# Transformer block with delta-rule and sparse attention and a feed-forward stage

A Trainium2 kernel in Tile, and a series of changes to it. Each change is traced through the code, then its result is given.

The kernel multiplies in split form, a rounded F32R part plus its remainder, and writes projections, eight delta-rule heads and queries, keys and values to DRAM scratch. Sparse attention then runs 32 items, four groups of eight 128-query tiles, whose steps `at3` places at fractional times. For each item `peak` takes the smallest masked negated score, `weights` builds key-by-query scores in a `pT` bank and turns them into `P` with an exponential, and `values` accumulates `P` times `vv` into `O`, whose column 64 is the denominator that `join` inverts. The remaining output projections and the feed-forward stage follow. The framework derives semaphores and slot waits from the accesses of each tile.

## The inputs

The reference program's inputs, by name, type and shape:

~~~text
x: float32 [1, 1024, 1024]
norm_mix: float32 [1, 1024]
w_in: float32 [1, 1024, 8768]
dn_conv: float32 [1, 4, 3072]
dn_a_log: float32 [1, 8]
dn_dt_bias: float32 [1, 8]
dn_out_norm: float32 [1, 128]
nsa_q_norm: float32 [1, 64]
nsa_k_norm_cmp: float32 [1, 64]
nsa_k_norm_slc: float32 [1, 64]
nsa_k_norm_win: float32 [1, 64]
cmp_pos_k: float32 [1, 32, 64]
cmp_w1_k: float32 [1, 2048, 128]
cmp_w2_k: float32 [1, 128, 64]
cmp_pos_v: float32 [1, 32, 64]
cmp_w1_v: float32 [1, 2048, 128]
cmp_w2_v: float32 [1, 128, 64]
w_proj_dn: float32 [1, 1024, 1024]
w_proj_nsa: float32 [1, 1024, 1024]
w_out: float32 [1, 1024, 1024]
norm_mlp: float32 [1, 1024]
w_up: float32 [1, 1024, 4096]
w_down: float32 [1, 4096, 1024]
~~~

## The kernel

This version passes the check below. Parts that the changes do not touch are left out, as marked.

~~~python
from contextlib import ExitStack
from types import SimpleNamespace
import numpy as np
import concourse.bass as bass
import concourse.tile as tile
from concourse import mybir
from concourse._compat import with_exitstack
F32 = mybir.dt.float32
F32R = mybir.dt.float32r
BF16 = mybir.dt.bfloat16
AF = mybir.ActivationFunctionType
OP = mybir.AluOpType
AX = mybir.AxisListType
PSUM = bass.MemoryType.PSUM
DRAM = bass.MemoryType.DRAM
S = 1024
D = 1024
NT = 8
NDN = 8
NG = 4
NCMP = 63
DFF = 4096
EPS = 1e-6
BIG = 1e35
FLT_MIN = 1.17549435e-38
ASTR = 128 * 128 + 128
CH = 64
WB = 5
CONST = (("ident", "tri", "blk", "ones", "anyv"), ("m1", "m2", "l1", "l2"),
         ("msel", "mwin", "okm", "addm", "hot", "gsel", "edge", "mcmp"))
def slope(h):
    return float(np.float32(2.0 ** (-8.0 * (h + 1) / 16)))
def constants():
# ... lines 34 to 62 left out
    addm = np.where(forced, 1e9, np.where(j <= bt, 0.0, -1e30)).astype(f).reshape(128, 128)
    def far(pos):
        v = np.stack([-f(slope(h)) * (pos - 512).astype(f) for h in range(16)]).reshape(4, 4, -1)
        out = []
        for _ in range(3):
            hi = (v.view(np.uint32) & np.uint32(0xFFFFF000)).view(f)
            out.append(hi)
            v = v - hi
        return np.concatenate(out, 1)
# ... lines 72 to 92 left out
def prep(I):
    f = np.float32
    I = {k: np.asarray(v, dtype=f) for k, v in I.items()}
    con = np.ascontiguousarray
    def units(w, n):
        k, c = w.shape
        return con(w.reshape(k // 128, 128, n, c // n).transpose(2, 1, 0, 3))
# ... lines 100 to 125 left out
def body(ctx: ExitStack, tc: tile.TileContext, A, out):
    nc = tc.nc
    V, SC, GP, PE, SY = nc.vector, nc.scalar, nc.gpsimd, nc.tensor, nc.sync
    _, AT, _, _ = constants()
    PL, stacks = SimpleNamespace(), {}
    def pool(n, bufs=1, side="left", **kw):
        stacks[n] = ExitStack()
        setattr(PL, n, stacks[n].enter_context(tc.tile_pool(name=n, bufs=bufs, side=side, **kw)))
    def bank(n, bufs):
        pool(n, bufs, space=PSUM)
    def shut(*names):
        for n in names:
            stacks.pop(n).close()
    cp = ctx.enter_context(tc.tile_pool(name="consts", bufs=1))
    wp = ctx.enter_context(tc.tile_pool(name="wp", bufs=1))
    pool("cq")
    dr = ctx.enter_context(tc.tile_pool(name="scratch", bufs=1, space=DRAM))
    def f(ap):
        return ap.bitcast(F32) if ap.dtype == F32R else ap
    def act(o, i, fn=AF.Copy, **kw):
        return SC.activation(o, i, fn, **kw)
    def mm(o, l, r, start, stop):
        return PE.matmul(o, l, r, start=start, stop=stop, skip_group_check=True)
    def dup(ap, n):
        p = ap.shape[0]
        return ap.rearrange("p (n d) -> p n d", n=n).unsqueeze(2).to_broadcast([p, n, 2, 64])
    def split(src, hi, lo):
        act(hi, src)
        V.tensor_tensor(lo, src, f(hi), OP.subtract)
    def gemm(ps, ks):
        n = len(ks)
        for i, (lh, ll, rh, rl) in enumerate(ks):
            mm(ps, lh, rh, i == 0, False)
            mm(ps, lh, rl, False, False)
            mm(ps, ll, rh, False, i == n - 1)
    cst = {}
    def load_consts(pool, i):
        n = f"cst{i}"
        w = A[n].shape[1] if i < 2 else AT["mcmp"][1]
        cst[i] = pool.tile([128, (w + 63) // 64 * 64 if i == 2 else w], F32, name=n, bufs=1)[:, 0:w]
        SY.dma_start(cst[i], A[n][:, 0:w])
    def K(n):
        i, o, w = AT[n]
        return cst[i][:, o:o + w]
# ... lines 170 to 173 left out
    ctx.enter_context(tc.tile_pool(name="pad", bufs=1, side="right")).tile([128, 8], F32, name="pad")
# ... lines 175 to 178 left out
    sm_raw = PL.pa.tile([128, 8, 64], F32, name="smr")
    SY.dma_start(sm_raw, A["w_sm"])
    cols = cp.tile([128, A["cols"].shape[1]], F32, name="cols")
    SY.dma_start(cols, A["cols"])
    for half in range(2):
        for k in range(8):
            xs.append(PL.pa.tile([128, 512], F32, name=f"x{half}{k}"))
            SY.dma_start(xs[-1], A["x"][k, :, half * 512:(half + 1) * 512])
        if half == 0:
            load_consts(cp, 0)
            cp_raw = [wp.tile([128, 4, 128], F32, name="wr", bufs=3) for _ in range(2)]
# ... lines 190 to 192 left out
    rows = cp.tile([128, A["rows"].shape[1]], F32, name="rows")
    SY.dma_start(rows, A["rows"][0].partition_broadcast(128))
    mhalf = cp.tile([128, 64], F32, name="mhalf")
    GP.memset(mhalf, -0.5)
    def rsqrt(o, ss, scale, eps):
        n = ss.shape[1]
        V.tensor_scalar(o, ss, scale, eps, op0=OP.mult, op1=OP.add)
        GP.tensor_tensor(o, o, mhalf[:ss.shape[0], :n], OP.pow)
    def root_rows(sa, ps, tag, sb, r4, rd=None):
        p = ps.tile([128, 512], F32, name=tag)
# ... lines 203 to 205 left out
        d = sb.tile([128, 512], F32, name="rd" if rd is None else "tmp", bufs=rd or 1)
# ... lines 207 to 209 left out
        p = ps.tile([128, 512], F32, name=tag)
        mm(p, K("ones"), flat(d), True, True)
        return p
    gcd = dr.tile([8, 1024], F32, name="gcd")
    ond = dr.tile([8, 128, 1024], F32, name="ond")
    odd = dr.tile([8, 128, 1024], F32, name="odd")
    mxd = dr.tile([8, 128, 1024], F32, name="mxd")
    gtd = dr.tile([16, 128, 1024], F32, name="gtd")
    nsd = dr.tile([16, 128, 1024], F32, name="nsd")
    x1d = dr.tile([8, 128, 1024], F32, name="x1d")
    acd = dr.tile([16, 7, 128, 512], F32, name="acd")
    nvd = dr.tile([2, 1024, 256], F32, name="nvd")
    asc = [dr.tile([NT, ASTR], F32, name=f"asc{i}") for i in range(2)]
    xzs = [dr.tile([2, NT, ASTR], F32, name=f"xzs{i}") for i in range(2)]
    def parts(wr, w=128):
        wh = wp.tile([128, 4, w], F32R, name="wh", bufs=WB)
        wl = wp.tile([128, 4, w], F32R, name="wl", bufs=WB)
        act(wh, wr)
        V.tensor_tensor(wl, wr, f(wh), OP.subtract)
        return [(wh[:, k], wl[:, k]) for k in range(4)]
    def unit(src):
        ks = []
        for i in range(2):
            wr = wp.tile([128, 4, 128], F32, name="wr", bufs=3)
            SY.dma_start(wr, src[:, 4 * i:4 * i + 4])
            ks += parts(wr)
        return ks
    hh = PL.hp.tile([128, 8, S], F32R, name="hh")
    hl = PL.hp.tile([128, 8, S], F32R, name="hl")
    def proj(ps, ks, half):
        sl = slice(half * 512, (half + 1) * 512)
        gemm(ps, [(ks[k][0], ks[k][1], hh[:, k, sl], hl[:, k, sl]) for k in range(8)])
    HALF = [slice(0, 512), slice(512, 1024)]
    turn_g = [0]
    def gtile(w=512):
        turn_g[0] += 1
        if turn_g[0] % 2:
            return PL.gb.tile([128, w], F32, name="g") if hasattr(PL, "gb") else PL.pT.tile([128, w], F32, name="T")
        return PL.ga.tile([128, w], F32, name="g")
    def flat(ap):
        return ap.rearrange("p a b -> p (a b)")
    due = []
    def at(step, rank, fn, *args):
        due.append((step, rank, len(due), fn, args))
    sm = parts(sm_raw[:, 0:4], 64) + parts(sm_raw[:, 4:8], 64)
    rows_r = PL.hp.tile([128, 2, 512], F32, name="rr")
    col_r = PL.hp.tile([128, 64], F32, name="cr")[:, 0:8]
    def x_part(half, k):
        x = xs[8 * half + k]
        sl = HALF[half]
        act(hh[:, k, sl], x, AF.Copy, scale=cols[:, k:k + 1])
        V.scalar_tensor_tensor(hl[:, k, sl], x, cols[:, k:k + 1], f(hh[:, k, sl]), op0=OP.mult, op1=OP.subtract)
    def x_sums(half):
        sa = [PL.pa.tile([128, 512], F32, name=f"sa{i}") for i in range(2)]
        for k in range(8):
# ... lines 265 to 267 left out
            sq = PL.pa.tile([128, 512], F32, name="sq", bufs=4)
# ... lines 269 to 272 left out
    def x_root(half, sa):
        p = root_rows(sa, PL.ps, "s", PL.pa, col_r[:, 4 * half:4 * half + 4])
        act(rows_r[:, half], p)
    def small_out(half, ps):
        V.tensor_tensor(exT[:, HALF[half]], ps, rows_r[0:64, half], OP.mult)
    def by_block(ap):
        return ap.rearrange("p (b l) -> p b l", l=16)
# ... lines 280 to 287 left out
    CX = {}
    exT = PL.pb.tile([64, S], F32, name="exT")
    CX["x", 0] = PL.pb.tile([128, 2 * S], F32, name="cx")
# ... lines 291 to 303 left out
    p_sm, p_cp = [PL.pc.tile([128, 512], F32, name="c") for _ in range(2)]
# ... lines 305 to 310 left out
    gates = PL.cq.tile([128, NT, 48], F32, name="gates")
    gc = PL.cq.tile([128, 8, NT], F32, name="gc")
    eg = PL.cq.tile([128, 8, NT], F32, name="eg")
    ek = PL.cq.tile([128, 8, NT], F32, name="ek")
    beta = PL.cq.tile([128, 8, NT], F32, name="beta")
    hbeta = PL.cq.tile([128, 8, NT], F32, name="hbeta")
    beg = PL.cq.tile([128, 8, NT], F32, name="beg")
    def gating():
        pb = PL.pb
        ext = PL.pt.tile([128, NT, 64], F32, name="tp")
# ... lines 321 to 326 left out
        th = pb.tile([128, 8, NT], F32, name="th")
# ... lines 328 to 330 left out
        xa = pb.tile([128, 8, NT], F32, name="xa")
        V.tensor_tensor(xa, ext[:, :, 8:16].rearrange("p t h -> p h t"),
                        rows[:, 8:16].unsqueeze(2).to_broadcast([128, 8, NT]), OP.add)
        e = pb.tile([128, 8, NT], F32, name="e")
        V.scalar_tensor_tensor(e, xa, -1.0, xa, op0=OP.mult, op1=OP.max)
        act(e, e, AF.Exp, scale=-1.0)
        na = pb.tile([128, 8], F32, name="na")
        act(na, rows[:, 0:8], AF.Exp)
        V.tensor_scalar(na, na, -1.0, None, op0=OP.mult)
        s1 = pb.tile([128, 8, NT], F32, name="s1")
# ... lines 341 to 343 left out
        s2 = pb.tile([128, 8, NT], F32, name="th")
        V.tensor_tensor(s2, s1, s1, OP.mult)
        ln = pb.tile([128, 8, NT], F32, name="ln")
# ... lines 347 to 353 left out
        pg = PL.pc.tile([128, 64], F32, name="c")
        mm(pg, K("tri"), ln.rearrange("p h t -> p (h t)"), True, True)
        act(gc, pg.rearrange("p (h t) -> p h t", t=NT))
        pg = PL.pc.tile([128, 64], F32, name="c")
# ... lines 358 to 362 left out
        pg = PL.pc.tile([64, 128], F32, name="c")
        PE.transpose(pg, gc.rearrange("p h t -> p (h t)"), ident)
        gct = pb.tile([64, 128], F32, name="gct")
        act(gct, pg)
        SY.dma_start(gcd.rearrange("h (t k) -> (h t) k", k=128), gct)
    kcb = PL.cq.tile([128, NG, 128], F32, name="kcb")
    vcb = PL.cq.tile([128, NG, 128], F32, name="vcb")
    def cp_prep(u):
        CX["w", u] = unit(A["w_cp"][u])
    def cp_rows(u, half):
        if half == 0:
            CX["x", u] = PL.pb.tile([128, 2 * S], F32, name="cx")
        ps = gtile()
        proj(ps, CX["w", u], half)
        cp_out(u, half, ps)
    def cmp_load(v):
        pos = PL.pb.tile([128, 16], F32, name="pos", bufs=2)
        SY.dma_start(pos, A["cpos"][v])
        CX["pos", v] = pos
        CX["w2", v] = PL.pb.tile([128, 64], F32, name="w2", bufs=2)
        SY.dma_start(CX["w2", v], A["cw2"][v])
    def cmp_hidden(u, i):
        v = u // 2
        x = CX["x", u]
        w1 = wp.tile([128, 4, 128], F32, name="wr", bufs=3)
        SY.dma_start(w1, A["cw1"][v, i])
        if i == 0:
            CX["h", u] = PL.ps.tile([128, 2, NCMP], F32, name="s")
# ... lines 391 to 395 left out
        if u % 2 == 0:
            if i == 0:
                CX["pb", v] = PL.pb.tile([128, 4, 128], F32, name="pb")
            p = CX["pb", v]
            t_ = PL.pb.tile([128, 4, 128], F32, name="pt")
# ... lines 401 to 404 left out
    def cmp_act(u):
        pb = PL.pb
        bp = PL.pc.tile([128, 1], F32, name="c")
        for j in range(4):
            mm(bp, CX["pb", u][:, j, :], K("ones")[:, 0:1], j == 0, j == 3)
        bias = pb.tile([128, 1], F32, name="bias", bufs=2)
        V.tensor_copy(bias, bp)
        a = pb.tile([128, 2, 2, NCMP], F32, name="ga", bufs=1)
        for i in range(2):
            act(a[:, i], CX["h", 2 * u + i], AF.Identity, bias=bias)
        b = pb.tile([128, 2, 2, NCMP], F32, name="gb", bufs=1)
# ... lines 416 to 423 left out
    def cmp_out(u):
        pb = PL.pb
        pc = PL.pc.tile([128, 4, 64], F32, name="c")
# ... lines 427 to 434 left out
        kr = pb.tile([64, 4, 64], F32, name="ga")
        act(kr[:NCMP], pc[:NCMP], AF.Copy, scale=0.5)
        sq = pb.tile([64, 4, 64], F32, name="gb")
        V.tensor_tensor(sq[:NCMP], kr[:NCMP], kr[:NCMP], OP.mult)
        ss = pb.tile([64, 4], F32, name="kss")
        V.tensor_reduce(ss[:NCMP], sq[:NCMP], axis=AX.X, op=OP.add)
        rk = pb.tile([64, 4], F32, name="krk")
# ... lines 442 to 444 left out
        kcs = pb.tile([64, NG, 2, 64], F32, name="pt")
# ... lines 446 to 448 left out
    def cmp_keys():
        pt = PL.pc.tile([128, 4, 64], F32, name="c")
        for g in range(NG):
            PE.transpose(pt[:, g, :], CX["kcs"][:, g].rearrange("p a b -> p (a b)"), ident[:64, :64])
        GP.memset(kcb, 0.0)
        act(kcb[0:64, :, 0:64], pt[0:64])
        act(kcb[64:128, :, 64:128], pt[64:128])
# ... lines 456 to 475 left out
    zer = pd.tile([128, 1024], F32, name="gcB", bufs=1)
# ... lines 477 to 481 left out
    og = pd.tile([128, 1], F32, name="og", bufs=1)
    V.tensor_scalar(og, cols[:, 16:17], 0.5, None, op0=OP.mult)
    qcol = pd.tile([128, 1], F32, name="qcol", bufs=1)
    V.tensor_scalar(qcol, cols[:, 17:18], -0.125, None, op0=OP.mult)
    def b3(ap, n=128):
        return ap.unsqueeze(2).to_broadcast([128, 4, n])
    def bm(n):
        return K(n).unsqueeze(1).to_broadcast([128, 4, 64])
    def t4(name, bufs, n=128):
        return pd.tile([128, 4, n], F32, name=name, bufs=bufs)
    def t2(name, bufs):
        return PL.p2.tile([128, 4, 128], F32, name=name, bufs=bufs)
    zs = [pd.tile([128, 4, 128], F32, name=f"zs{i}", bufs=1) for i in range(2)]
# ... lines 495 to 498 left out
    qks = [pd.tile([128, 6, 64], F32, name=f"qk{i}", bufs=1) for i in range(3)]
# ... lines 500 to 502 left out
    def flip(src, pool="pt", name="tp"):
        pt = getattr(PL, pool).tile([128, 4, 128], F32, name=name)
        for i in range(4):
            PE.transpose(pt[:, i, :], src[:, i, :], ident)
        return pt
    def four(l, r):
        p = PL.ps.tile([128, 4, r.shape[2]], F32, name="s")
        for i in range(4):
            mm(p[:, i, :], l[:, i, :], r[:, i, :], True, True)
        return p
    def each(l, r):
        p = PL.ps.tile([128, 4, 64], F32, name="s")
        for i in range(4):
            for q in Q2:
                mm(p[q, i, :], l[q, i, :], r[q, i, :], True, True)
        return p
    def pairs(l, r):
        p = PL.ps.tile([128, 4, 64], F32, name="s")
        for i in range(4):
            for q in Q2:
                mm(p[q, i, :], l[:, i, q], r[:, i, q], True, True)
        return p
    def diag(ap):
        v = ap.rearrange("t c -> (t c)").rearrange("(b r) -> b r", r=16 * 128 + 16)
        return v[:, 0:2048].rearrange("b (i c) -> b i c", c=128)[:, :, 0:16]
    def dense(ap, sl):
        return ap[sl, 0:16384].rearrange("t (p c) -> p t c", p=128)
    def move(ap, sl, t, load):
        for q in Q2:
            d = dense(ap, sl)[q, :, q]
            SY.dma_start(t[q] if load else d, d if load else t[q])
    def head(h, s0):
        H = {}
        a_, xz = asc[h % 2], xzs[h % 2]
        S4 = [slice(0, 4), slice(4, 8)]
        def decay_rows():
            H["gcB"] = gcB = pd.tile([128, S], F32, name="gcB", bufs=1)
            SY.dma_start(gcB, gcd[h].partition_broadcast(128))
        def prep(s):
            H["w", s] = unit(A["w_dn"][h * 4 + s])
        def conv(s, half):
# ... lines 544 to 546 left out
            xp = pd.tile([128, 515], F32, name="xp", bufs=2)
# ... lines 548 to 563 left out
        def k_natural(half):
# ... lines 565 to 568 left out
            ss = pd.tile([128, 4], F32, name="ss", bufs=4)
# ... lines 570 to 609 left out
        def blocks():
            ab = pd.tile([64, 16, 16], F32, name="ab", bufs=1)
            SY.dma_start(ab, diag(a_))
            xi = pd.tile([64, 2, 16, 16], F32, name="xi", bufs=1)
            X = xi[:, 0]
            V.memset(X, 0.0)
            V.memset(X.rearrange("p a b -> p (a b)")[:, 0:256:17], 1.0)
            xt = pd.tile([64, 64], F32, name="xt", bufs=1)
# ... lines 618 to 630 left out
        def row_decay():
            gcB = H["gcB"]
            H["gl"] = gl = pd.tile([128, 16], F32, name="gl", bufs=2)
            act(gl, gcB[:, CH - 1::CH], AF.Exp)
            act(gcB, gcB, AF.Exp)
        def q_sums(half):
            sq = t4("tmp", 1)
            act(sq, H["ac", 0, half], AF.Square)
            ps = PL.pt.tile([128, 4], F32, name="tp")
            for i in range(4):
                for q, o in (Q2, Q2[::-1]):
                    mm(ps[o, i:i + 1], sq[:, i, q], K("ones")[:, 0:1], True, True)
            rq = pd.tile([128, 4], F32, name="rq", bufs=4)
            rsqrt(rq, ps, 1.0, 4 * EPS)
            V.tensor_scalar(rq, rq, float(np.float32(128.0 ** -0.5)), None, op0=OP.mult)
            H["rq", half] = rq
        def k_q(half):
# ... lines 648 to 650 left out
            w = pd.tile([128, 4, 256], F32, name="wq", bufs=2)
            GP.tensor_tensor(w[:, :, 64:192], ac, H["gcB"].rearrange("p (t c) -> p t c", c=128)[:, S4[half]],
                             OP.mult)
            H["wq", half] = w
        def v_natural(half):
            ps = flip(H.pop(("ac", 2, half)))
            v_ = t4("vb", 2)
            V.tensor_tensor(v_, ps, b3(hbeta[:, h, S4[half]]), OP.mult)
            H["vb", half] = v_
# ... lines 660 to 668 left out
        def inv_y(level, half):
            H["y", half] = y = t4("y", 2, 64)
            act(y, each(H["n", half][level], H["z", half]))
# ... lines 672 to 681 left out
        def u_w(half):
            z, vb = zs[half], H["vb", half]
            u = t2("u", 2)
            p = PL.ps.tile([128, 4, 128], F32, name="s")
            for i in range(4):
                for q in Q2:
                    mm(p[q, i, :], z[q, i, q], vb[q, i, :], True, True)
            act(u, p)
            H["u", half] = u
# ... lines 691 to 694 left out
        def chunk(c):
            half, i, q = c // 8, (c % 8) // 2, c % 2
            P_ = slice(64 * q, 64 * q + 64)
            Q_ = slice(64 - 64 * q, 128 - 64 * q)
# ... lines 699 to 702 left out
            ps = PL.pc.tile([128, 128], F32, name="c")
            if St is None:
                V.tensor_copy(vn[P_], u[P_, i, :])
            else:
                mm(ps, H["wq", half][:, i, q * 128:(q + 1) * 128], St, True, False)
                V.tensor_tensor(vn[P_], u[P_, i, :], ps[P_], OP.subtract)
            if c < 15:
                p2 = PL.pc.tile([128, 128], F32, name="c")
                mm(p2, H["ke", half][:, i, :], vn, True, True)
                H["S"] = Sn = PL.p2.tile([128, 128], F32, name="St", bufs=2)
                if St is None:
                    V.tensor_copy(Sn, p2)
                else:
                    V.scalar_tensor_tensor(Sn, St, H["gl"][:, c:c + 1], p2, op0=OP.mult, op1=OP.add)
            k = 64 * (i + q)
            mm(ps, H["qk", half].rearrange("p a b -> p (a b)")[:, k:k + 128], vn, St is None, True)
            act(o[Q_, i, :], ps[Q_], AF.Copy, scale=H["rq", half][Q_, i:i + 1])
        def out_norm(half):
# ... lines 721 to 723 left out
            ss = PL.p2.tile([128, 4], F32, name="oss", bufs=4)
            V.tensor_reduce(ss, sq, axis=AX.X, op=OP.add)
            rsqrt(ss, ss, 1.0 / 128, EPS)
            GP.tensor_tensor(o, o, b3(ss), OP.mult)
        def out_turn(half):
            pt = flip(H["o", half], "pc", "c")
# ... lines 730 to 763 left out
    def fill_rows(src, dst):
        w = {}
        def prep():
            w[0] = unit(src)
        def go(half):
            ps = gtile()
            proj(ps, w[0], half)
            x = PL.pf.tile([128, 512], F32, name="fx", bufs=2)
            V.tensor_tensor(x, ps, rows_r[:, half], OP.mult)
            act(x, x, AF.Tanh, scale=0.5)
            SY.dma_start(dst[:, half * 512:(half + 1) * 512], x)
        return prep, [lambda s, i=i: at(s, 1, go, i) for i in range(2)]
    def fill_nb(u):
        w, X = [], {}
        def prep():
            for kp in range(4):
                wr = wp.tile([128, 2, 256], F32, name="wr", bufs=3)
                SY.dma_start(wr, A["w_nb"][u, kp])
                wh = wp.tile([128, 2, 256], F32R, name="wh", bufs=WB)
                wl = wp.tile([128, 2, 256], F32R, name="wl", bufs=WB)
                split(wr, wh, wl)
                w.append((wh, wl))
        def go(t):
# ... lines 787 to 790 left out
            x = PL.p2.tile([128, 256], F32, name="nx", bufs=4)
# ... lines 792 to 797 left out
            ss = PL.p2.tile([128, 4], F32, name="fss", bufs=2)
            V.tensor_reduce(ss, sq.rearrange("p (a b) -> p a b", a=4), axis=AX.X, op=OP.add)
            rsqrt(ss, ss, 1.0 / 64, EPS)
            x4 = x.rearrange("p (a b) -> p a b", a=4)
            V.tensor_tensor(x4, x4, ss.unsqueeze(2).to_broadcast([128, 4, 64]), OP.mult)
            X[t] = x
        def turn(t):
            tk = slice(t * 128, (t + 1) * 128)
            x = X.pop(t)
            pt = PL.pt.tile([128, 2, 128], F32, name="tp")
            for i in range(2):
                PE.transpose(pt[:, i, :], x[:, i * 128:(i + 1) * 128], ident)
            o = PL.p2.tile([128, 2, 128], F32, name="fo", bufs=2)
# ... lines 811 to 816 left out
        def plan(s, j):
            for t in (2 * j, 2 * j + 1):
                at(s, 1, go, t)
                if u not in (2, 3):
                    at(s + 2, -0.5 + 0.1 * (t % 2), turn, t)
        return prep, [lambda s, j=j: plan(s, j) for j in range(4)]
# ... lines 823 to 825 left out
    for h in range(NDN):
        head(h, s)
        last = s
        s += 8
        fills = gts if h == 7 else nbs[6:] if h == 6 else [nbs[h], gts.pop(0)]
# ... lines 831 to 835 left out
    END, FULL = last + 24, last + 28
    def tail_b():
        shut("pb")
        pool("pf", side="right")
        pool("p2", side="right")
        for i in range(2):
            vns.append(PL.p2.tile([128, 128], F32, name=f"vn{i}", bufs=1))
            GP.memset(vns[i], 0.0)
    def tail_c():
        shut("pc", "ps", "pt", "gb", "pd", "p2")
        del PL.gb
        for n, b in (("S", 2), ("T", 2), ("m", 2), ("o", 1)):
            bank("p" + n, b)
        pool("pn")
    def tail_d():
        shut("pf", "hp")
        pool("pr", side="right")
# ... lines 853 to 855 left out
    msel = mwin = mcmp = okm = addm = hot = identb = capd = capw = maskb = gsel = far = QC = nsp = mts = O = None
    def sparse_setup():
        nonlocal msel, mwin, mcmp, okm, addm, hot, identb, capd, capw, maskb, gsel, far, QC, nsp, mts, O
        pn = PL.pn
        load_consts(pn, 2)
        msel, mwin = K("msel"), K("mwin")
        okm = K("okm").rearrange("p (t c) -> p t c", t=8)
        addm = K("addm").rearrange("p (t c) -> p t c", t=8)
        hot = K("hot").rearrange("p (r q) -> p r q", r=4)
        identb, capd, capw = [pn.tile([128, 128], BF16, name=f"cb{i}") for i in range(3)]
        V.tensor_copy(identb, K("ident"))
        for o, sign, base in ((capd, 1, 0), (capw, -1, -1)):
            GP.memset(o, 0.0)
            GP.affine_select(o, o, [[sign, 128]], OP.is_ge, 1e30, base=base, channel_multiplier=-sign)
        maskb = pn.tile([128, 8, 64], BF16, name="maskb")
        raw = pn.tile([128, 512], F32, name="junk", bufs=2)
        SY.dma_start(raw, A["cst2"][:, AT["mcmp"][1]:])
        V.tensor_copy(flat(maskb), raw)
        gsel = pn.tile([128, 64], F32R, name="gsel")[:, 0:NG]
        V.tensor_copy(gsel, K("gsel"))
        raw = pn.tile([128, 256], F32, name="junk", bufs=2)
        SY.dma_start(raw, A["kcc"])
        far = pn.tile([128, 256], F32R, name="far")
        V.tensor_copy(far, raw)
        QC = [[pn.tile([128, 4, 128], F32R, name=f"qc{i}{j}") for j in range(4)] for i in range(2)]
        for t in range(8):
            a = QC[t // 4][t % 4]
            V.tensor_copy(a[64:96], hot[64:96])
            V.tensor_copy(a[96:128].rearrange("p r (h c) -> p r h c", h=2), K("edge")[96:128, 2 * t:2 * t + 2]
                          .unsqueeze(1).unsqueeze(3).to_broadcast([32, 4, 2, 64]))
        nsp = [pn.tile([128, 80], F32, name=f"nsp{i}") for i in range(2)]
        for a in nsp:
            GP.memset(a, 0.0)
        mts = [pn.tile([128, 112], F32R, name=f"mts{i}") for i in range(2)]
        for a in mts:
            V.tensor_copy(a, nsp[0][:, 0:1].to_broadcast([128, 112]))
        O = PL.po.tile([128, 4, 128], F32, name="o")
    def keys(g):
        p = PL.pr if g % 2 else PL.pn
        ks = p.tile([128, 2, S], F32R, name="ks")
        kd = p.tile([128, 2, S], F32R, name="kd")
        vv = p.tile([128, NT, 2, 128], F32, name="vv")
        GP.memset(vv[:, :, :, 64:65], 1.0)
        kk[g] = ks, kd, vv
        keys_half(g, 0)
    def keys_half(g, c):
        ks, kd, _ = kk[g]
        sl = slice(c * 512, (c + 1) * 512)
        src = nsd[4 + g // 2:8:2, 64 * (g % 2):64 * (g % 2) + 64, sl].rearrange("b p t -> p b t")
        ra, rb = [PL.pn.tile([128, 2, 512], F32, name=n) for n in ("ra", "rb")]
# ... lines 906 to 908 left out
        SY.dma_start(rb[64:128], src)
        act(ks[:, :, sl], ra)
        act(kd[:, :, sl], rb)
        V.tensor_tensor(kd[0:64, :, sl], rb[0:64], f(kd[0:64, :, sl]), OP.subtract)
    def values_of(g):
        for br in range(2):
            SY.dma_start(kk[g][2][:, :, br, 0:64],
                         nvd[br, :, 64 * g:64 * g + 64].rearrange("(t p) c -> p t c", p=128))
    def queries(g, t):
        raw = PL.pn.tile([128, 4, 128], F32, name="qraw", bufs=3)
        src = nsd[8 + 2 * g:10 + 2 * g, :, t * 128:(t + 1) * 128].rearrange("a (r d) t -> d (a r) t", r=2)
        SY.dma_start(raw[0:64], src)
        SY.dma_start(raw[64:128], src)
        return raw
    def g2(ap):
        return ap.rearrange("p a b -> p (a b)")
    def at3(when, fn, *args):
        if when < 0:
            when = max(1.6 * when, 1e-3 * when - 4.9)
        at(FULL + 1 + when, 0.5, fn, *args)
    kk = {}
    def mtile(*shape):
        return PL.pm.tile(list(shape), F32, name="m")
    times, ends = [], []
    def finish_items():
        for e, join, turn_out, turn_store, br in ends:
            e = min([x for x in times if x >= e], default=e) + 1e-6
            at3(e + 0.08, join, br)
            if br:
                at3(e + 0.3, turn_out)
                at3(e + 0.4, turn_store)
    def item(i, g, t):
        X = {}
        adds = V if i == 31 else GP
        gt = gates[:, t, 12 * g:12 * g + 12].rearrange("p (r c) -> p r c", c=3)
        spans = []
# ... lines 945 to 947 left out
        def load():
            if t == 0:
                keys(g)
            X["qr"] = queries(g, t)
            X["qn"] = qn = PL.pn.tile([128, 2, 128], F32, name="qn", bufs=2)
            SY.dma_start(qn, nsd[8 + 2 * g:10 + 2 * g, :, t * 128:(t + 1) * 128].rearrange("a p t -> p a t"))
        def parts():
            qr = X["qr"]
            X["qd"] = qd = PL.pn.tile([128, 4, 128], F32R, name="qd", bufs=5)
            act(qd, qr)
            act(qc()[0:64], qr[0:64])
            V.tensor_tensor(qd[64:128], qr[64:128], f(qd[64:128]), OP.subtract)
        def qc():
            return QC[t // 4][t % 4]
        def cmp_scores():
            psc = mtile(128, 4, 64)
            mm(g2(psc), gsel[:, g:g + 1].to_broadcast([128, 128]), far, True, False)
            mm(psc, identb, maskb[:, t:t + 1, :].to_broadcast([128, 4, 64]), False, False)
            for a in range(2):
                mm(g2(psc[:, 2 * a:2 * a + 2, :]), X["qn"][:, a, :], kcb[:, g, :], False, True)
            pc = PL.pn.tile([128, 4, 64], F32, name="pc", bufs=4)
            mx = PL.pn.tile([128, 4], F32, name="cmx", bufs=2)
            sm = PL.pn.tile([128, 4], F32, name="csm", bufs=2)
# ... lines 971 to 975 left out
        def cmp_choose():
            pc, sm = X["pc"], X["sm"]
            rc = PL.pn.tile([128, 4], F32, name="rc", bufs=4)
            V.reciprocal(rc, sm)
            if t >= 4:
                pp = PL.pn.tile([128, 4, 64], F32, name="pp", bufs=2)
                V.scalar_tensor_tensor(pp, pc, FLT_MIN, pc, op0=OP.is_ge, op1=OP.mult)
                V.tensor_tensor(pp, pp, rc.unsqueeze(2).to_broadcast([128, 4, 64]), OP.mult)
                V.scalar_tensor_tensor(pp, pp, FLT_MIN, pp, op0=OP.is_ge, op1=OP.mult)
                pr = PL.pn.tile([128, 16, 4], F32, name="pr", bufs=2)
                V.tensor_reduce(pr.rearrange("p a b -> p (a b)"), pp.rearrange("p r c -> p c r"), axis=AX.X, op=OP.add)
                im = PL.pn.tile([128, 16], F32, name="im", bufs=2)
                V.tensor_reduce(im, pr[:, :, 0:3], axis=AX.X, op=OP.add)
                V.scalar_tensor_tensor(im, pr[:, :, 3], 0.5, im, op0=OP.mult, op1=OP.add)
                V.scalar_tensor_tensor(im[:, 1:16], pr[:, 0:15, 3], 0.5, im[:, 1:16], op0=OP.mult, op1=OP.add)
                V.tensor_tensor(im, im, okm[:, t, :], OP.mult)
                V.tensor_tensor(im, im, addm[:, t, :], OP.add)
                m8 = PL.pn.tile([128, 8], F32, name="m8", bufs=2)
                V.max(m8, im)
                V.match_replace(im, m8, im, -3e38)
                V.tensor_scalar(nsp[t % 2][:, 64:80], im, -2e38, None, op0=OP.is_gt)
            V.tensor_tensor(rc.rearrange("p (b a) -> p b a", b=2), rc.rearrange("p (b a) -> p b a", b=2),
                            gt.rearrange("p (a b) c -> p b a c", a=2)[:, :, :, 0], OP.mult)
            X["rc"] = rc
        def choice():
            X["ch"] = p = mtile(80, 128)
            PE.transpose(p, nsp[t % 2], ident)
        def choice_rows():
            p = X["ch"]
            act(qc()[64:80], p[64:80].unsqueeze(1).to_broadcast([16, 4, 128]))
        def cmp_turn():
            p = mtile(128, 2, 128)
            for b in range(2):
                PE.transpose(p[:, b, :], g2(X["pc"][:, 2 * b:2 * b + 2, :]), ident)
            X["pT"] = p
        def cmp_part():
            p = X["pT"]
            X["pT"] = pT = PL.pn.tile([128, 2, 128], F32, name="PT", bufs=2)
            act(pT, p)
        def cmp_values():
            pT = X["pT"]
            p = mtile(128, 256)
            for b in range(2):
                mm(p[:, b * 128:(b + 1) * 128], pT[:, b, :], vcb[:, g, :], True, True)
            X["acc"] = p
        def cmp_out():
            p = X["acc"].rearrange("p (a b) -> p a b", a=4)
            X["acc"] = acc = PL.pn.tile([128, 4, 64], F32, name="acc", bufs=4)
            V.tensor_tensor(acc, p, X["rc"].unsqueeze(2).to_broadcast([128, 4, 64]), OP.mult)
        def peak(br, r, a, b):
            t0, n = spans[br]
            w = b - a
            if "mx" not in X:
                X["mx"] = PL.pn.tile([128, 2, 4], F32, name="mx", bufs=2)
                if t >= 4:
                    X["mx2"] = PL.pn.tile([128, 4], F32, name="mx2", bufs=2)
            ps = PL.pS.tile([128, 512], F32, name="S")
            mm(ps[:, :w], qc()[0:96, r, :], kk[g][0][0:96, br, t0 * 128 + a:t0 * 128 + b], True, True)
            mask = msel[:, 128 * (7 - t):] if br == 0 else mwin[:, 128 * (3 - n):]
            junk = PL.pn.tile([128, 512], F32, name="junk", bufs=2)
            o = X["mx2"][:, r:r + 1] if a else X["mx"][:, br, r:r + 1]
            V.tensor_tensor_reduce(junk[:, :w], ps[:, :w], mask[:, a:b], 1.0, 3e38, OP.add, OP.min, o)
        def peaks():
            mx = X["mx"]
            if t >= 4:
                V.tensor_tensor(mx[:, 0], mx[:, 0], X["mx2"], OP.min)
            mt = mts[i % 2]
            V.tensor_copy(mt[:, 96:104], g2(mx))
            V.tensor_tensor(mt[:, 104:112], g2(mx), f(mt[:, 96:104]), OP.subtract)
        def peak_rows():
            X["pk"] = p = mtile(112, 128)
            PE.transpose(p, f(mts[i % 2]), ident)
        def peak_set():
            p = X["pk"]
            for r in range(4):
                act(qc()[96:112, r, :], p[96:112], AF.Copy, scale=hot[96:112, r, 0:1])
        def weights(br, k):
            ks, kd, vv = kk[g]
            kt = slice(k * 128, (k + 1) * 128)
            ps = PL.pT.tile([128, 4, 128], F32, name="T")
            mm(g2(ps), kd[:, br, kt], g2(X["qd"]), True, False)
            cap = capd if k == t else capw if br == 1 and k == t - 2 else None
            mm(g2(ps), ks[:, br, kt], g2(qc()), False, True)
            if cap is not None:
                V.tensor_tensor(ps, ps, cap.unsqueeze(1).to_broadcast([128, 4, 128]), OP.add)
            P = PL.pr.tile([128, 4, 128], F32, name="P", bufs=6)
            act(P, ps, AF.Exp, scale=-1.0)
            X[br, k] = P
        def values(br, k, first, last):
            vv = kk[g][2]
            P = X.pop((br, k))
            for r in range(4):
                for q in Q2:
                    mm(O[q, 2 * (r % 2) + r // 2, 0:65], P[:, r, q], vv[:, k, br, 0:65], first and r == 0, last)
        def join(br):
            c = PL.pr.tile([128, 64], F32, name="coef", bufs=2)[:, 0:4]
            V.reciprocal(c, O[:, :, 64])
            V.tensor_tensor(c.rearrange("p (b a) -> p b a", b=2), c.rearrange("p (b a) -> p b a", b=2),
                            gt.rearrange("p (a b) c -> p b a c", a=2)[:, :, :, br + 1], OP.mult)
            b = PL.pr.tile([128, 4, 64], F32, name="bs", bufs=2)
            V.tensor_tensor(b, O[:, :, 0:64], c.unsqueeze(2).to_broadcast([128, 4, 64]), OP.mult)
            acc = X["acc"]
            adds.tensor_tensor(acc, acc, b, OP.add)
        def turn_out():
            X["out"] = p = mtile(128, 2, 128)
            for b in range(2):
                PE.transpose(p[:, b, :], g2(X["acc"][:, 2 * b:2 * b + 2, :]), ident)
        def turn_store():
            o = PL.pr.tile([128, 2, 128], F32, name="ot", bufs=2)
            act(o, X["out"])
            SY.dma_start(ond[2 * g:2 * g + 2, :, t * 128:(t + 1) * 128].rearrange("a p q -> p a q"), o)
# ... lines 1087 to 1105 left out
        for j, args in enumerate(pk):
            at3(i - 1.47 + 1.0 * j / len(pk), peak, *args)
        at3(i - 0.42, peaks)
        at3(i - 0.3, peak_rows)
        at3(i - 0.2, peak_set)
        tiles = [(0, k) for k in [t] + list(range(t))]
        tiles += [(1, k) for k in [t, t - 2, t - 1] if k >= 0]
        n = len(tiles)
        lag = min(0.3, 2.5 / n)
        for j, (br, k) in enumerate(tiles):
            at3(i + j / n, weights, br, k)
            first = j == 0 or tiles[j - 1][0] != br
            last = j == n - 1 or tiles[j + 1][0] != br
            j0 = j - (0 if br == 0 else t + 1)
            e = i + (j + (j0 % 2 == 0 and not last)) / n + lag
            times.append(e)
            at3(e, values, br, k, first, last)
            if last:
                ends.append((e, join, turn_out, turn_store, br))
    D_ = {}
    def dn_rows(half):
        D_["o", half] = oh, ol = [PL.pr.tile([128, 8, 512], F32R, name=n) for n in ("oh", "ol")]
        for k in range(0, 8, 2):
            raw = PL.pn.tile([128, 2, 512], F32, name="ra" if k % 4 else "rb")
            SY.dma_start(raw, odd[k:k + 2, :, half * 512:half * 512 + 512].rearrange("a p t -> p a t"))
            split(raw, oh[:, k:k + 2], ol[:, k:k + 2])
    def dn_weights(half, c):
        D_["w", half, c] = unit(A["w_pd"][c])
    def dn_part(half, c, j):
        oh, ol = D_["o", half]
        ks = D_["w", half, c]
        if j == 0:
            D_["y"] = PL.ga.tile([128, 512], F32, name="g")
        for k in (2 * j, 2 * j + 1):
            mm(D_["y"], ks[k][0], oh[:, k], k == 0, False)
            mm(D_["y"], ks[k][0], ol[:, k], False, False)
            mm(D_["y"], ks[k][1], oh[:, k], False, k == 7)
    def dn_gate(half, c):
        sl = slice(half * 512, half * 512 + 512)
        th = PL.pr.tile([128, 512], F32, name="th", bufs=1)
        SY.dma_start(th, gtd[c, :, sl])
        V.scalar_tensor_tensor(th, th, 1.0, D_["y"], op0=OP.add, op1=OP.mult)
        SY.dma_start(mxd[c, :, sl], th)
    seq = [(g, t) for g in range(NG) for t in range(8)]
    for half in range(2):
        at3(0.2 + 16 * half, dn_rows, half)
        for c in range(8):
            e = 1.5 + 2 * (8 * half + c)
            if half and c >= 6:
                e = 22 + 2 * c
            at3(e - 0.5, dn_weights, half, c)
# ... lines 1157 to 1167 left out
    pool("py", 4)
    shut("po", "pm", "pT", "pS", "ga", "pr")
    pool("pf", 4, side="right")
    bank("pq", 4)
    def big(right):
        return (PL.pf if right else PL.pe).tile([128, 8, 512], F32R, name="big")
    def t512(p, name, bufs=None):
        return p.tile([128, 512], F32, name=name, **({} if bufs is None else dict(bufs=bufs)))
    rows_o, mixes, ks = [], [], {}
    for half in range(2):
        rows_o.append([PL.py.tile([128, 8, 512], F32R, name="o") for _ in range(2)])
        mixes.append([big(True) for _ in range(2)])
    def ns_rows(half):
        for k in range(8):
            raw = t512(PL.pw, "a11")
            SY.dma_start(raw, ond[k, :, HALF[half]])
            split(raw, rows_o[half][0][:, k], rows_o[half][1][:, k])
    def ns_merge(c, half):
        if c not in ks:
            ks[c] = unit(A["w_pn"][c])
        oh, ol = rows_o[half]
        mh, ml = mixes[half]
# ... lines 1190 to 1192 left out
        py = t512(PL.pq, "V")
        gemm(py, [(*ks[c][k], oh[:, k], ol[:, k]) for k in range(8)])
        V.scalar_tensor_tensor(th, th, 1.0, py, op0=OP.add, op1=OP.mult)
        GP.tensor_tensor(md, md, th, OP.add)
        act(mh[:, c], md, AF.Copy, scale=0.5)
        V.scalar_tensor_tensor(ml[:, c], md, 0.5, f(mh[:, c]), op0=OP.mult, op1=OP.subtract)
# ... lines 1199 to 1207 left out
    CB = 3
    def out_proj(half, c):
        mh, ml = mixes[half]
        if half == 0 or c >= CB:
            ks[c] = unit(A["w_o"][c])
        x = t512(PL.p5, "c", 8) if half else t512(PL.pw, "a12" if c < 4 else "a21")
        x1[half].append(x)
        SY.dma_start(x, A["x"][c, :, HALF[half]])
        ps = t512(PL.pq, "V")
        gemm(ps, [(*ks[c][k], mh[:, k], ml[:, k]) for k in range(8)])
        V.tensor_tensor(x, x, ps, OP.add)
        SY.dma_start(x1d[c, :, HALF[half]], x)
# ... lines 1220 to 1222 left out
        else:
            sq = t512(PL.pw, "tmp", 2)
            act(sq, x, AF.Square)
            (V if half else GP).tensor_tensor(sums[half], sums[half], sq, OP.add)
    def root(half):
        return root_rows(sums[half], PL.pq, "Q", PL.pw, PL.p5.tile([128, 4], F32, name="r4", bufs=1), 2)
    def sub(o, a, b, eng=None):
        (eng or GP).tensor_tensor(o, a, b, OP.subtract)
    R = {}
    def parts_of(n, src, i, eng=V):
        act(R[n][:, i], src)
        sub(R[n][:, 4 + i], src, f(R[n][:, i]), eng)
    def norm_first(r):
        R["raw"] = raw = f(big(False))
        R["B11"], R["B21"] = big(True), big(True)
        for k in range(8):
            V.scalar_tensor_tensor(raw[:, k], x1[0][k], cols[:, 8 + k:9 + k], r, op0=OP.mult, op1=OP.mult)
            parts_of("B21" if k >= 4 else "B11", raw[:, k], k % 4)
    def norm_second(r):
        raw = R["raw"]
        R["T2"], R["T3"] = big(True), big(True)
        b12, b22, t = [], [], []
        def head(j):
            b12.append(t512(PL.p5, "b", 4))
            V.scalar_tensor_tensor(b12[j], x1[1][j], cols[:, 8 + j:9 + j], r, op0=OP.mult, op1=OP.mult)
            sub(raw[:, j], b12[j], raw[:, j], V)
            b22.append(t512(PL.p5, "c", 8))
            V.scalar_tensor_tensor(b22[j], x1[1][4 + j], cols[:, 12 + j:13 + j], r, op0=OP.mult, op1=OP.mult)
        def second(j):
            t.append(t512(PL.p5, "c", 8))
            sub(t[j], b22[j], raw[:, j], V)
            parts_of("T2", t[j], j)
# ... lines 1255 to 1260 left out
        for j in range(4):
            sub(b12[j], b22[j], b12[j])
            parts_of("T3", b12[j], j)
        R["T4"], R["T1"] = big(False), big(False)
        for j in range(4):
            sub(raw[:, 4 + j], raw[:, 4 + j], t[j])
            parts_of("T4", raw[:, 4 + j], j)
        yield
        for j in range(4):
            parts_of("T1", raw[:, j], j)
        R["B22"] = big(False)
        for j in range(4):
            parts_of("B22", b22[j], j, GP)
        yield
    def weights_of(blocks, p, home):
# ... lines 1276 to 1284 left out
        wh = wp.tile([128, 512], F32R, name="wh", bufs=WB)
        wl = wp.tile([128, 512], F32R, name="wl", bufs=WB)
# ... lines 1287 to 1290 left out
    W = {}
    def up_load(n, *blocks):
        for b in blocks:
            if n < NP:
                i, k = int(b[1]) - 1, int(b[2]) - 1
                a = t512(PL.pw, b, 2 if b == "a22" else None)
                SY.dma_start(a.rearrange("p (a b) -> p a b", a=4), A["w_u"][2 * n + i][:, 4 * k:4 * k + 4])
                W[n, b] = a
    SIDE = {1: "B11", 2: "B21", 6: "T2", 4: "T4", 7: "T3", 5: "T1", 3: "B22"}
# ... lines 1300 to 1359 left out
    NP, LEAD = 16, 4
# ... lines 1361 to 1365 left out
    J, NC = 8, 2
    turns = [(1, 2, 6, 5, 7, 3, 4), (2, 1, 5, 6, 3, 7, 4)]
    dorder = [(n, i, p) for n in range(NC) for p in turns[n] for i in range(J)]
    ADDS = {1: [(0, 0)], 2: [(0, 0)], 6: [(0, 1)], 4: [(1, 0)], 7: [(1, 0), (1, 1)], 5: [(1, 1)], 3: [(0, 1)]}
    LAST = {7: "a11", 3: "a12", 5: "a21", 4: "a22"}
    RING = 6
    DW, DB, G_, DP, X1 = {}, {}, {}, {}, {}
    def down_load(n, i, b):
        if n < NC:
            k = 2 * (J * n + i)
            m, d = int(b[1]) - 1, int(b[2]) - 1
            DW[n, i, b] = t = t512(PL.pg if d == 0 else PL.ph, b, J)
            SY.dma_start(t, A["w_d"][k + d, m])
    def down_side(q):
        if q < len(dorder):
            n, i, p = dorder[q]
            DB[q] = t = t512(PL.pg, "bb", RING)
            SY.dma_start(t, acd[J * n + i, p - 1])
    def down_prep(q):
# ... lines 1385 to 1387 left out
        ah = PL.pg.tile([128, 512], F32R, name="ah", bufs=5)
        al = PL.pg.tile([128, 512], F32R, name="al", bufs=5)
# ... lines 1390 to 1439 left out
    def x_load(c, h):
        X1[c, h] = t512(PL.ph, f"x{c}{h}", 1)
        SY.dma_start(X1[c, h], x1d[c, :, HALF[h]])
# ... lines 1443 to 1452 left out
    END_U = order.index((NP - 1, 7))
# ... lines 1454 to 1477 left out
_INS = ["x", "w_dn", "w_gt", "w_sm", "w_cp", "w_nb", "w_pd", "w_pn", "w_o", "w_u", "w_d", "cols", "rows", "cw1", "cpos",
        "cw2", "cst0", "cst1", "cst2", "kx", "kcc"]
def kernel(**inputs):
# ... lines 1481 to 1485 left out
    for n in _INS:
        feed[f"in_{n}_dram"] = arrays[n]
        A[n] = nc.dram_tensor(f"in_{n}_dram", arrays[n].shape, F32, kind="ExternalInput").ap()
    out = nc.dram_tensor("out_0_dram", (D, S), F32, kind="ExternalOutput").ap()
# ... lines 1490 to 1494 left out
~~~

## The check

Each version is built for the chip and then run in the instruction-level simulator with its race detector on. The run must end, and the outputs must be finite and agree with the reference within bounds. A version can fail by a data race (a PSUM bank conflict among them), a semaphore race, a deadlock, NaN or inf, wrong values, a read of memory that it has not written, or a refusal by the build. The simulator fills memory that was never written with NaN and refuses most reads of bytes that still belong to an earlier tile. Tile gives a tile its slot at its first write; tiles of one tag take their slots in the order in which the code first writes them, while other ready work may be reordered; a deadlock over slots is found when the kernel is built.

## Change 1, to the kernel above

~~~diff
--- before.py
+++ after.py
@@ -862,11 +862,8 @@
         okm = K("okm").rearrange("p (t c) -> p t c", t=8)
         addm = K("addm").rearrange("p (t c) -> p t c", t=8)
         hot = K("hot").rearrange("p (r q) -> p r q", r=4)
-        identb, capd, capw = [pn.tile([128, 128], BF16, name=f"cb{i}") for i in range(3)]
+        identb = pn.tile([128, 128], BF16, name="cb")
         V.tensor_copy(identb, K("ident"))
-        for o, sign, base in ((capd, 1, 0), (capw, -1, -1)):
-            GP.memset(o, 0.0)
-            GP.affine_select(o, o, [[sign, 128]], OP.is_ge, 1e30, base=base, channel_multiplier=-sign)
         maskb = pn.tile([128, 8, 64], BF16, name="maskb")
         raw = pn.tile([128, 512], F32, name="junk", bufs=2)
         SY.dma_start(raw, A["cst2"][:, AT["mcmp"][1]:])
~~~

`sparse_setup` now allocates `identb` alone under the tag `cb` and no longer builds `capd` and `capw`, while `weights` is left as it was. Two things are to be checked: whether `identb` is still complete before `cmp_scores` multiplies by it, and whether `weights` still excludes the out-of-range keys of the diagonal and window-edge tiles from `P`.

`identb` is the only tile of tag `cb`. `V.tensor_copy(identb, K("ident"))` writes it once, and `cmp_scores` reads it in a later `mm`, so the framework's read-after-write wait orders the two. That place holds.

`capd` and `capw` start as `None`, and `sparse_setup` now assigns neither. `cap = capd if k == t else capw if br == 1 and k == t - 2 else None` therefore gives `None` on every tile, and the addition is skipped. The peak carried in rows 96:112 of `qc()` was taken by `peak` under `msel` or `mwin`, so it bounds permitted keys only.

The first item has `t` 0, and its first tile is the diagonal. Scores are negated (`scale=-1.0`), and `far` gives each key `-f(slope(h)) * (pos - 512)`, so later keys weigh more. `slope(0)` is 0.7071. Query 0 may see only key 0, yet key 63 stands 63 × 0.7071 = 44.5 above it by position. The fp32 range ends at e^88.7. Differences in q·k add to this or take from it, and where an excluded key ends up past that range, `act(P, ps, AF.Exp, scale=-1.0)` writes inf into `P`.

Verdict: it produces NaN or inf.

Result: the version produced NaN or inf.

~~~text
NonfiniteError: dt.float32@T_11670_set:[[512, 128], [1, 512]]_acted has 434 nonfinite elements, 0.6622314453125%
~~~

## Change 2, to the kernel above

This one passes the check and is taken as given; some later changes start from it.

~~~diff
--- before.py
+++ after.py
@@ -844,7 +844,7 @@
     def tail_c():
         shut("pc", "ps", "pt", "gb", "pd", "p2")
         del PL.gb
-        for n, b in (("S", 2), ("T", 2), ("m", 2), ("o", 1)):
+        for n, b in (("S", 2), ("T", 2), ("m", 1), ("o", 2)):
             bank("p" + n, b)
         pool("pn")
     def tail_d():
@@ -853,9 +853,9 @@
     at(14, -9, tail_b)
     at(END, -9, tail_c)
     at(FULL + 0.95, -9, tail_d)
-    msel = mwin = mcmp = okm = addm = hot = identb = capd = capw = maskb = gsel = far = QC = nsp = mts = O = None
+    msel = mwin = mcmp = okm = addm = hot = identb = capd = capw = maskb = gsel = far = QC = nsp = mts = M = O = None
     def sparse_setup():
-        nonlocal msel, mwin, mcmp, okm, addm, hot, identb, capd, capw, maskb, gsel, far, QC, nsp, mts, O
+        nonlocal msel, mwin, mcmp, okm, addm, hot, identb, capd, capw, maskb, gsel, far, QC, nsp, mts, M, O
         pn = PL.pn
         load_consts(pn, 2)
         msel, mwin = K("msel"), K("mwin")
@@ -1055,9 +1055,9 @@
             ps = PL.pT.tile([128, 4, 128], F32, name="T")
             mm(g2(ps), kd[:, br, kt], g2(X["qd"]), True, False)
             cap = capd if k == t else capw if br == 1 and k == t - 2 else None
-            mm(g2(ps), ks[:, br, kt], g2(qc()), False, True)
+            mm(g2(ps), ks[:, br, kt], g2(qc()), False, cap is None)
             if cap is not None:
-                V.tensor_tensor(ps, ps, cap.unsqueeze(1).to_broadcast([128, 4, 128]), OP.add)
+                mm(ps, identb, cap.unsqueeze(1).to_broadcast([128, 4, 128]), False, True)
             P = PL.pr.tile([128, 4, 128], F32, name="P", bufs=6)
             act(P, ps, AF.Exp, scale=-1.0)
             X[br, k] = P
~~~

## Change 3, to the kernel above

~~~diff
--- before.py
+++ after.py
@@ -1055,9 +1055,9 @@
             ps = PL.pT.tile([128, 4, 128], F32, name="T")
             mm(g2(ps), kd[:, br, kt], g2(X["qd"]), True, False)
             cap = capd if k == t else capw if br == 1 and k == t - 2 else None
-            mm(g2(ps), ks[:, br, kt], g2(qc()), False, True)
+            mm(g2(ps), ks[:, br, kt], g2(qc()), False, cap is None)
             if cap is not None:
-                V.tensor_tensor(ps, ps, cap.unsqueeze(1).to_broadcast([128, 4, 128]), OP.add)
+                mm(ps, identb, cap.unsqueeze(1).to_broadcast([128, 4, 128]), False, True)
             P = PL.pr.tile([128, 4, 128], F32, name="P", bufs=6)
             act(P, ps, AF.Exp, scale=-1.0)
             X[br, k] = P
~~~

In `weights` the addition of `cap` to `ps` moves from a Vector `tensor_tensor` to a third matmul with `identb`, which now closes the group. Two things are to be checked: whether the BF16 product of `identb` and the broadcast `cap` masks the same keys as before, and whether the sums already in `ps` survive until that matmul accumulates onto them.

A matmul computes `lhsT.T @ rhs`. `identb` holds 1.0 on its diagonal and 0.0 elsewhere, both exact in BF16, and `cap` holds 0 or the BF16 value of 1e30. Output row p, column j is one product 1.0 × cap[p, j] plus 127 products of 0.0 with finite numbers, so it equals the value that the Vector add took from the same tile. The zero-step broadcast repeats it over four blocks of 128, the 512 columns of `ps`. Excluded entries get 1e30, well inside fp32, and their exponential is 0.

`ps` is 4 × 128 fp32, 2 KiB, one bank held by this tile until `act` has read it. The first `mm` starts the group and sets the written bits of all 512 columns on 128 partitions. The second and third pass start as `False`. The PSUM page of the Trainium skill says such a matmul adds where the bit is set, and that the closing flag has no effect on trn2.

No other start falls in that bank meanwhile, and `act` waits for the third matmul. Both sums survive and the mask is exact.

Verdict: it passes the check.

Result: the version passed the check.

## Change 4, to the kernel above

~~~diff
--- before.py
+++ after.py
@@ -1054,12 +1054,13 @@
             kt = slice(k * 128, (k + 1) * 128)
             ps = PL.pT.tile([128, 4, 128], F32, name="T")
             mm(g2(ps), kd[:, br, kt], g2(X["qd"]), True, False)
-            cap = capd if k == t else capw if br == 1 and k == t - 2 else None
             mm(g2(ps), ks[:, br, kt], g2(qc()), False, True)
-            if cap is not None:
-                V.tensor_tensor(ps, ps, cap.unsqueeze(1).to_broadcast([128, 4, 128]), OP.add)
             P = PL.pr.tile([128, 4, 128], F32, name="P", bufs=6)
             act(P, ps, AF.Exp, scale=-1.0)
+            if k == t:
+                GP.affine_select(P, P, [[0, 4], [1, 128]], OP.is_ge, 0.0, base=0, channel_multiplier=-1)
+            elif br == 1 and k == t - 2:
+                GP.affine_select(P, P, [[0, 4], [-1, 128]], OP.is_ge, 0.0, base=-1, channel_multiplier=1)
             X[br, k] = P
         def values(br, k, first, last):
             vv = kk[g][2]
~~~

`weights` no longer adds `cap` to `ps` before the exponential but zeroes the excluded entries of `P` afterwards with `affine_select` on GpSimd. Two things are to be checked: whether both `affine_select` patterns keep exactly the entries that `capd` and `capw` kept, and whether exponentials of uncapped scores leave nothing non-finite in the `P` that `values` reads.

Keys are the partitions of `P` and queries its last axis, because `ks` and `kd` are the stationary operands. `capd` kept j − p ≥ 0. The new pattern `[[0, 4], [1, 128]]` with base 0 and multiplier −1 is the same test on each of four blocks. `capw` kept p − j − 1 ≥ 0, and `[[0, 4], [-1, 128]]` with base −1 and multiplier 1 repeats that. The selections agree.

The exponential now runs before the selection. `peak` took its minimum under `msel` or `mwin`, so the peak bounds permitted keys only. On the diagonal tile of the first item, `t` 0, query 0 may see key 0 alone. `far` gives keys `-f(slope(h)) * (pos - 512)` in the negated score, and `slope(0)` is 0.7071, so key 63 stands 63 × 0.7071 = 44.5 higher by position.

The fp32 range ends at e^88.7, and where differences in q·k carry an excluded key past it, `act(P, ps, AF.Exp, scale=-1.0)` writes inf. The selection would put 0.0 there before `values` reads, but the check refuses the inf in `P` as the activation writes it.

Verdict: it produces NaN or inf.

Result: the version produced NaN or inf.

~~~text
NonfiniteError: dt.float32@T_11680_set:[[512, 128], [1, 512]]_acted has 434 nonfinite elements, 0.6622314453125%
~~~

## Change 5, on top of change 2

~~~diff
--- before.py
+++ after.py
@@ -889,7 +889,8 @@
         mts = [pn.tile([128, 112], F32R, name=f"mts{i}") for i in range(2)]
         for a in mts:
             V.tensor_copy(a, nsp[0][:, 0:1].to_broadcast([128, 112]))
-        O = PL.po.tile([128, 4, 128], F32, name="o")
+        O = [PL.po.tile([128, 4, 128], F32, name="o") for _ in range(2)]
+        M = PL.pm.tile([128, 2, 256], F32, name="m")
     def keys(g):
         p = PL.pr if g % 2 else PL.pn
         ks = p.tile([128, 2, S], F32R, name="ks")
@@ -1066,14 +1067,15 @@
             P = X.pop((br, k))
             for r in range(4):
                 for q in Q2:
-                    mm(O[q, 2 * (r % 2) + r // 2, 0:65], P[:, r, q], vv[:, k, br, 0:65], first and r == 0, last)
+                    mm(O[br][q, 2 * (r % 2) + r // 2, 0:65], P[:, r, q], vv[:, k, br, 0:65], first, last)
         def join(br):
+            o = O[br]
             c = PL.pr.tile([128, 64], F32, name="coef", bufs=2)[:, 0:4]
-            V.reciprocal(c, O[:, :, 64])
+            V.reciprocal(c, o[:, :, 64])
             V.tensor_tensor(c.rearrange("p (b a) -> p b a", b=2), c.rearrange("p (b a) -> p b a", b=2),
                             gt.rearrange("p (a b) c -> p b a c", a=2)[:, :, :, br + 1], OP.mult)
             b = PL.pr.tile([128, 4, 64], F32, name="bs", bufs=2)
-            V.tensor_tensor(b, O[:, :, 0:64], c.unsqueeze(2).to_broadcast([128, 4, 64]), OP.mult)
+            V.tensor_tensor(b, o[:, :, 0:64], c.unsqueeze(2).to_broadcast([128, 4, 64]), OP.mult)
             acc = X["acc"]
             adds.tensor_tensor(acc, acc, b, OP.add)
         def turn_out():
~~~

`O` becomes two `po` tiles, one per branch, `values` passes `first` as the start flag for every `r`, and a tile `M` is declared in `pm`. Two things are to be checked: whether the declared `M` leaves the single `m` slot free for `mtile`, and whether each `r` region of `O[br]` keeps its first key tile's sum when later key tiles accumulate.

`M` carries tag `m` in `pm`, which has one buffer, but no line writes or reads `M`. A tile gets its slot at its first write, so `M` takes none and stands nowhere in the order of first writes. `mtile` keeps the slot.

`O[br]` is 4 × 128 fp32, one 2 KiB bank. With `first` as start flag, the first key tile issues eight starting matmuls, four `r` by two halves of 64 partitions. The PSUM page of the Trainium skill says a start clears the written bits of the whole bank over the quadrants written, and leaves the data. Each later `r` clears the bits of the earlier ones, so only `r` 3 keeps its bits. The next key tile overwrites `r` 0, 1 and 2.

At `t` 1 the order is `k` 1, then 0, so the diagonal sum is lost. For query 255 the nearest remaining key is 127, and 128 × `slope(0)` is 90.5 below its own key by `far`. By position alone column 64 falls to about 1e-39, whose reciprocal exceeds 3.4e38. `V.reciprocal(c, o[:, :, 64])` writes inf into `coef`.

Verdict: it produces NaN or inf.

Result: the version produced NaN or inf.

~~~text
NonfiniteError: coef_11939 has 76 nonfinite elements, 14.84375%
~~~

## Change 6, on top of change 2

~~~diff
--- before.py
+++ after.py
@@ -844,7 +844,7 @@
     def tail_c():
         shut("pc", "ps", "pt", "gb", "pd", "p2")
         del PL.gb
-        for n, b in (("S", 2), ("T", 2), ("m", 1), ("o", 2)):
+        for n, b in (("S", 2), ("T", 2), ("m", 2), ("o", 1)):
             bank("p" + n, b)
         pool("pn")
     def tail_d():
~~~

The buffer counts in `tail_c` are set to two for `pm` and one for `po`, with the cap still added by the `identb` matmul. Two things are to be checked: whether the pools opened there, together with `ga`, fit the PSUM banks, and whether one `po` buffer serves every `O` tile that the code writes.

A PSUM bank is 2 KiB per partition and there are eight. The version it starts from opened 2 + 2 + 1 + 2 = 7 here, and the new counts are 2 + 2 + 2 + 1 = 7. Every tile of these pools fits one bank: `ps` and `O` are 512 fp32, and the largest `mtile` is 256, padded to a bank. One bank remains for `ga`, whose `g` tiles in this phase are 512 fp32, as in the kernel above, which opens the same counts. The pools fit, and the second `pm` buffer only removes waits.

`PL.po.tile` is called once, in `sparse_setup`, so `po` needs one slot, held until `shut("po", "pm", "pT", "pS", "ga", "pr")`. Both branches use that `O` in turn. `join` is placed 0.08 after a branch's last `values`. The other branch of the item first writes 2/n later, at least 2/11 = 0.18, or 1/2 when `t` is 0, so `join` is issued first and its reads hold the write back. After branch 1 the next item's first `values` follows by at least 1/11 + 0.3 - 2.5/11 = 0.16, so the same holds there.

That write starts with `first and r == 0`, which clears the bank's written bits for its half, and `r` 1 to 3 then overwrite. The cap matmul goes to a `pT` bank and touches neither pool.

Verdict: it passes the check.

Result: the version passed the check.

## Change 7, on top of change 2

~~~diff
--- before.py
+++ after.py
@@ -889,7 +889,8 @@
         mts = [pn.tile([128, 112], F32R, name=f"mts{i}") for i in range(2)]
         for a in mts:
             V.tensor_copy(a, nsp[0][:, 0:1].to_broadcast([128, 112]))
-        O = PL.po.tile([128, 4, 128], F32, name="o")
+        O = [PL.po.tile([128, 4, 128], F32, name="o") for _ in range(2)]
+        M = PL.pm.tile([128, 2, 256], F32, name="m")
     def keys(g):
         p = PL.pr if g % 2 else PL.pn
         ks = p.tile([128, 2, S], F32R, name="ks")
@@ -927,8 +928,12 @@
             when = max(1.6 * when, 1e-3 * when - 4.9)
         at(FULL + 1 + when, 0.5, fn, *args)
     kk = {}
-    def mtile(*shape):
-        return PL.pm.tile(list(shape), F32, name="m")
+    turn_m = [0]
+    def mtile(rows, *shape):
+        turn_m[0] += 1
+        n = int(np.prod(shape))
+        t = M[0:rows, turn_m[0] % 2, 0:n]
+        return t.rearrange("p (a b) -> p a b", a=shape[0]) if len(shape) == 2 else t
     times, ends = [], []
     def finish_items():
         for e, join, turn_out, turn_store, br in ends:
@@ -1066,14 +1071,15 @@
             P = X.pop((br, k))
             for r in range(4):
                 for q in Q2:
-                    mm(O[q, 2 * (r % 2) + r // 2, 0:65], P[:, r, q], vv[:, k, br, 0:65], first and r == 0, last)
+                    mm(O[br][q, 2 * (r % 2) + r // 2, 0:65], P[:, r, q], vv[:, k, br, 0:65], first, last)
         def join(br):
+            o = O[br]
             c = PL.pr.tile([128, 64], F32, name="coef", bufs=2)[:, 0:4]
-            V.reciprocal(c, O[:, :, 64])
+            V.reciprocal(c, o[:, :, 64])
             V.tensor_tensor(c.rearrange("p (b a) -> p b a", b=2), c.rearrange("p (b a) -> p b a", b=2),
                             gt.rearrange("p (a b) c -> p b a c", a=2)[:, :, :, br + 1], OP.mult)
             b = PL.pr.tile([128, 4, 64], F32, name="bs", bufs=2)
-            V.tensor_tensor(b, O[:, :, 0:64], c.unsqueeze(2).to_broadcast([128, 4, 64]), OP.mult)
+            V.tensor_tensor(b, o[:, :, 0:64], c.unsqueeze(2).to_broadcast([128, 4, 64]), OP.mult)
             acc = X["acc"]
             adds.tensor_tensor(acc, acc, b, OP.add)
         def turn_out():
~~~

`O` becomes one tile per branch with `first` as the start flag for every `r`, and `mtile` returns alternating halves of one lasting tile `M`. Two things are to be checked: whether each `r` region of `O[br]` keeps its first key tile's sum as later tiles accumulate, and whether each half of `M` is fully read before `mtile` hands it out again.

`O[br]` holds its four `r` regions in one bank, 4 × 128 fp32 = 2 KiB. On a branch's first key tile all four `r` now start, on each half of 64 partitions. The PSUM page of the Trainium skill gives a start's reach as the whole bank over the quadrants written, bits only. The start of `r` 1 thus clears the bits of `r` 0, and so on, until only `r` 3 has bits set. On the second key tile `r` 0 to 2 are overwritten instead of summed.

Every `mtile` has at most 256 columns and fits a half of `M`. The framework makes a write to a half wait for reads already issued, and the printed pairs `peak_rows`, `peak_set` and `turn_out`, `turn_store` stand at least 0.1 apart. The break needs nothing from this place.

For `t` 1 the tiles run `k` 1, then 0. Query 255 keeps only keys 0 to 127, the nearest 128 positions away: 128 × 0.7071 = 90.5 below its own key through `far`. By position alone its sum in column 64 is about 1e-39. The reciprocal passes 3.4e38, so `join` writes inf into `coef`.

Verdict: it produces NaN or inf.

Result: the version produced NaN or inf.

~~~text
NonfiniteError: coef_11923 has 76 nonfinite elements, 14.84375%
~~~
